# A change to a kernel

A Trainium2 kernel in raw Bass for eight cores. Each change is traced through the code before it is run; then its result is given, and at the end why.

## The inputs

From the reference program:

~~~python
D_MODEL = 2048
BATCH = 2
SEQ = 4096
DEPTH = 1
CHUNK = 64
N_MEM = 256
EPS = 1e-6
NEG = -1e30
MLA_HEADS = 8
MLA_NOPE = 128
MLA_ROPE = 64
MLA_V = 128
MLA_QLORA = 512
MLA_KVLORA = 256
MLA_WIDTH = MLA_HEADS * MLA_V
ROPE_THETA = 10000.0
QUERY_BLOCK = 128
SWA_HEADS = 8
SWA_KV_HEADS = 2
SWA_HEAD_DIM = 64
SWA_WIDTH = SWA_HEADS * SWA_HEAD_DIM
SWA_KV_WIDTH = SWA_KV_HEADS * SWA_HEAD_DIM
WINDOW = 128
WINDOW_CHUNKS = WINDOW // CHUNK
SWA_BLOCK = 128
MEM_HEADS = 4
MEM_HEAD_DIM = 128
MEM_WIDTH = MEM_HEADS * MEM_HEAD_DIM
MIX_WIDTH = MLA_WIDTH + SWA_WIDTH + MEM_WIDTH
N_BUCKETS = 32
MAX_DISTANCE = 128
IN_SIZES = (
    MLA_QLORA,
    MLA_KVLORA,
    MLA_ROPE,
    MLA_WIDTH,
    SWA_WIDTH,
    SWA_KV_WIDTH,
    SWA_KV_WIDTH,
    SWA_WIDTH,
    MEM_WIDTH,
    MEM_WIDTH,
)
IN_WIDTH = 4160
kernel_name = "hybrid_mla_swa_sink_memory_block"
def setup_inputs(seed: int = 0) -> dict:
    key = jax.random.key(seed)
    ks = jax.random.split(key, 16)
    f32 = jnp.float32
    def nrm(k, shape, scale):
        return jax.random.normal(k, shape, f32) * scale
    def gain(k, shape):
        return 1.0 + 0.05 * jax.random.normal(k, shape, f32)
    return {
        "x": jax.random.normal(ks[0], (BATCH, SEQ, D_MODEL), f32),
        "mem": jax.random.normal(ks[1], (BATCH, N_MEM, D_MODEL), f32),
        "norm_in": gain(ks[2], (DEPTH, D_MODEL)),
        "w_in": nrm(ks[3], (DEPTH, D_MODEL, IN_WIDTH), D_MODEL ** -0.5),
        "norm_q": gain(ks[4], (DEPTH, MLA_QLORA)),
        "norm_kv": gain(ks[5], (DEPTH, MLA_KVLORA)),
        "w_uq": nrm(ks[6], (DEPTH, MLA_QLORA, MLA_HEADS * (MLA_NOPE + MLA_ROPE)), MLA_QLORA ** -0.5),
        "w_ukv": nrm(ks[7], (DEPTH, MLA_KVLORA, MLA_HEADS * (MLA_NOPE + MLA_V)), MLA_KVLORA ** -0.5),
        "attn_sinks": nrm(ks[8], (DEPTH, SWA_HEADS), 0.5),
        "rel_bias": nrm(ks[9], (N_BUCKETS, SWA_HEADS), 0.5),
        "norm_mem": gain(ks[10], (DEPTH, D_MODEL)),
        "w_mem_kv": nrm(ks[11], (DEPTH, D_MODEL, 2 * MEM_WIDTH), D_MODEL ** -0.5),
        "w_out": nrm(ks[12], (DEPTH, MIX_WIDTH, D_MODEL), MIX_WIDTH ** -0.5),
        "norm_final": gain(ks[13], (D_MODEL,)),
    }
~~~

## The kernel

This version passes the check below. Parts that the changes do not touch are left out, as marked.

~~~python
import contextlib
import numpy as np
import concourse.bass as bass
import concourse.mybir as mybir
from concourse.bass_utils import run_bass_kernel_spmd
F32 = mybir.dt.float32
BF16 = mybir.dt.bfloat16
I32 = mybir.dt.int32
AF = mybir.ActivationFunctionType
ALU = mybir.AluOpType
D = 2048
S = 4096
NB = 2
KB = 1024
SB0 = 16512
SBMAX = 229376
EPS = 1e-6
BIG = 30000.0
MLA_SCALE = 192.0 ** -0.5
MEM_SCALE = 128.0 ** -0.5
C_CQ, C_CKV, C_KPE, C_ZMLA, C_QSWA, C_KSWA, C_VSWA, C_ZSWA, C_QMEM, C_ZMEM = (
    0, 512, 768, 832, 1856, 2368, 2496, 2624, 3136, 3648)
ROLES = ((0, 1344), (1344, 1088), (2432, 896), (3328, 768))
ROLE_OF = (0, 3, 1, 2)
ROLE_AT = (1, 0, 2, 3)
NMAX = 11
SHORT = 30.0
PIN_X, PIN_W, PIN_E, PIN_GV, PIN_O = 0, 32768, 49152, 51200, 51360
def split4(t0, n):
    out = []
    while n > 0:
        k = min(4, n)
        out.append((t0, k))
        t0 += k
        n -= k
    return out
def tiles_of(role):
    t0, n = ROLES[role]
    s = t0 // 128
    return s, (t0 + n + 127) // 128 - s
def units_of(role):
    s, n = tiles_of(role)
    own = split4(s, n) if n != 9 else [(s, 4), (s + 4, 3), (s + 7, 2)]
    rest = split4(0, s)
    if rest:
        rest = [rest[-1]] + rest[:-1]
    return own, rest
TUNE = [(64, 200, 60, 1.7, .12, .5, 202, False), (48, 140, 40, 1.0, .12, .16, 204, False),
        (32, 200, 40, 2.5, .12, .16, 196, False), (48, 200, 60, 1.4, .2, .35, 196, True)]
class Stub:
    def __getitem__(self, k):
        return self
    def rearrange(self, *a, **k):
        return self
    def unsqueeze(self, *a):
        return self
    def to_broadcast(self, *a):
        return self
STUB = Stub()
def bisect_in(l, x):
    k = len(l)
    while k and l[k - 1] > x:
        k -= 1
    l.insert(k, x)
class Buf:
    __slots__ = ("t", "size", "first", "last", "off", "parts", "init", "name", "left", "pin")
class Part:
    __slots__ = ("buf", "w", "r", "bank", "rq", "lw", "lr", "old")
# ... lines 69 to 71 left out
class Prog:
    ENG = ("pe", "act", "dve", "pool", "sp")
    CE = ("pe", "act", "dve", "pool")
    LAT = {"pe": 0.3, "act": 0.2, "dve": 0.2, "pool": 0.25}
    def __init__(self, nc, sems, plan, tag, DB, pins):
        self.pins = pins
        self.nc = nc
        self.sem = sems
        self.plan = plan
        self.tag = tag
        self.DB = DB
        self.all = []
        self.bufs = []
        self.banks = []
    def buf(self, name, shape, dtype, pin=None):
# ... lines 87 to 89 left out
        b.size = (int(np.prod(shape[1:])) * (2 if dtype == BF16 else 4) + 31) // 32 * 32
        b.first = b.last = None
        b.parts = []
        b.init = None
# ... lines 94 to 96 left out
        else:
            b.off = self.plan["off"][len(self.bufs)]
            b.t = self.pins.get(pin)
        if b.t is None:
            b.t = self.nc.alloc_sbuf_tensor_at("%s_%s_%d" % (name, self.tag, len(self.bufs)), list(shape), dtype,
# ... lines 102 to 106 left out
    def part(self, buf, bank=None):
        p = Part()
        p.buf = buf
        p.w, p.r = [], []
        p.bank = bank
        p.rq = None
        p.old = False
        p.lw, p.lr = None, []
        if buf is not None:
            buf.parts.append(p)
        return p
    def new(self, name, shape, dtype, pin=None):
        b = self.buf(name, shape, dtype, pin)
        return b.t, self.part(b)
    def bank(self, n):
        v = len(self.banks)
        if n == 2 and v % 2:
            self.banks.append(None)
            v += 1
        for i in range(n):
            self.banks.append([self.part(None, v + i), n, v])
        return v
    def bpart(self, v):
        return self.banks[v][0]
    def dbk(self, v):
        return STUB if self.plan is None else self.DB[self.plan["bank"][v] // 2]
    def pf(self, v, c0, c1, p0=0, p1=128):
        if self.plan is None:
            return STUB
        b = self.plan["bank"][v]
        o = (b % 2) * 512
        return self.DB[b // 2][p0:p1, o + c0:o + c1]
    def op(self, eng, fn, reads=(), writes=(), cost=0.0, what="", glue=False, prio=0, rows=None):
        o = Op()
        o.i = len(self.all)
        o.eng = {eng: (fn, cost)} if isinstance(eng, str) else eng
        o.reads, o.writes = list(reads), list(writes)
# ... lines 144 to 149 left out
        o.prio = o.i + prio
        self.all.append(o)
        return o
    def dma(self, q, out_ap, in_ap, reads=(), writes=(), mb=1.0, out=False, what="", prio=0):
        o = self.op(q, lambda e: e.dma_start(out=out_ap, in_=in_ap), reads, writes, 0.4 if q == "sp" else 0.6, what,
                    prio=prio)
        o.mb = mb
        o.out = out
        o.load = not reads
    def graph(self):
        for o in self.all:
            o.succ = []
            o.npred = 0
            o.est = {e: 0.0 for e in o.eng}
            o.start = None
        for o in self.all:
            pred = {}
            def add(j):
                pred[j.i] = j
# ... lines 169 to 191 left out
    def schedule(self, limit, pewin, look, lload):
        self.graph()
        n = len(self.all)
        free = {e: 8.0 for e in self.ENG}
        ready = {e: set() for e in self.ENG}
        fifo = {e: [o for o in self.all if o.load and e in o.eng] for e in self.ENG}
        pes = [o for o in self.all if "pe" in o.eng]
        pehead = 0
        bankers = [o for o in self.all if o.banks]
        bankp = 0
        qfree = {"sp": 8.0, "pool": 8.0}
# ... lines 203 to 206 left out
        left = {}
        for o in self.all:
            for v in o.banks:
                left[v] = left.get(v, 0) + 1
        phys = {}
        bfree = [0.0] * 8
# ... lines 213 to 216 left out
        def room(add, when, lim):
            when = max(when, popped)
            if live + add <= lim:
                return when
            need = live + add - lim
            for t, size in gone:
                need -= size
                if need <= 0:
                    return max(when, t)
            return None
        def find(v, when):
# ... lines 228 to 242 left out
            return best
        for o in self.all:
            if o.npred == 0:
                for e in o.eng:
                    ready[e].add(o)
        count = 0
        while count < n:
# ... lines 250 to 254 left out
            mark = pes[pehead].i if pehead < len(pes) else n
            while bankp < len(bankers) and all(v in phys for v in bankers[bankp].banks):
                bankp += 1
            firstb = bankers[bankp].i if bankp < len(bankers) else n
            best = None
            for e in self.ENG:
                cand = []
                for o in ready[e]:
# ... lines 263 to 276 left out
                    if len(o.eng) > 1 and any(max(free[x], o.est[x]) + o.eng[x][1] < fin - 0.01 for x in o.eng):
                        continue
                    add = sum(b.size for b in o.bufs if b.first is None)
                    if add:
                        lim = limit - (0 if o.i <= head else min(24576, 6144 + 256 * (o.i - head)) if o.load else 4096 if o.i < mark + 40 else 8192)
                        if o.load:
                            for q in fifo:
                                for x in fifo[q]:
                                    if x.i >= o.i:
                                        break
                                    lim -= sum(b.size for b in x.bufs if b.first is None)
                        s = room(add, s, lim)
                        if s is None:
# ... lines 290 to 344 left out
            for b in o.bufs:
                b.last = max(b.last or 0.0, o.end)
                if b.left == 0:
                    bisect_in(gone, (b.last, b.size))
            while gone and gone[0][0] <= s:
                popped = gone[0][0]
# ... lines 351 to 362 left out
            if e == "pe":
                nxt = [x for x in self.all[o.i + 1:o.i + 12] if x.glue]
                glued = nxt[0] if o.what == "front" and not o.glue and nxt else None
            for j in o.succ:
                for x in j.est:
                    lat = self.LAT.get(e, 0.0) if x != e else (0.0 if e == "pe" else 0.07)
                    j.est[x] = max(j.est[x], o.end + lat)
                j.npred -= 1
                if j.npred == 0:
                    for x in j.eng:
                        ready[x].add(j)
        order = sorted(range(n), key=lambda i: (self.all[i].start, i))
        bank = {}
        for v in phys:
            for i in range(self.banks[v][1]):
                bank[v + i] = phys[v] + i
        span = max(o.end for o in self.all)
        return dict(order=order, bank=bank, eng=[next(iter(o.eng)) for o in self.all], span=span)
    def layout(self, plan, limit):
        pos = {i: k for k, i in enumerate(plan["order"])}
        first, last = {}, {}
        ids = {id(b): k for k, b in enumerate(self.bufs)}
        for o in self.all:
            for b in o.bufs:
                k = ids[id(b)]
                first[k] = min(first.get(k, 1 << 30), pos[o.i])
                last[k] = max(last.get(k, -1), pos[o.i])
        todo = sorted(first)
        size = [b.size for b in self.bufs]
        best = None
        orders = (lambda i: -size[i] * (last[i] - first[i] + 50), lambda i: (-size[i], first[i]),
                  lambda i: -(last[i] - first[i]), lambda i: (first[i], -size[i]),
                  lambda i: -size[i] * (last[i] - first[i] + 500), lambda i: -size[i] * size[i] * (last[i] - first[i] + 20))
        rnd = np.random.RandomState(7)
        for _ in range(16):
            w = {i: rnd.uniform(0.6, 1.4) * size[i] * (last[i] - first[i] + 100) for i in todo}
            orders += (lambda i, w=w: -w[i],)
        for key in orders:
# ... lines 401 to 407 left out
            for i in sorted((i for i in todo if i not in place), key=key):
                hit = sorted((place[j], place[j] + size[j]) for j in done if first[j] <= last[i] and first[i] <= last[j])
                at = 0
                for lo, hi in hit:
# ... lines 412 to 419 left out
        if best[0] <= limit:
            best = (best[0], self.spread(best[1], first, last, limit))
        plan["off"] = [best[1].get(i, 0) for i in range(len(self.bufs))]
        plan["top"] = best[0]
        return best[0] <= limit
    def spread(self, place, first, last, limit):
        ids = sorted(first)
        b = [self.bufs[i] for i in ids]
        at, size = np.array([place[i] for i in ids]), np.array([x.size for x in b])
        fi, la = np.array([first[i] for i in ids]), np.array([last[i] for i in ids])
        t0, t1 = np.array([x.first for x in b]), np.array([x.last for x in b])
        for _ in range(2):
            for k in sorted(range(len(ids)), key=lambda k: t0[k]):
# ... lines 433 to 448 left out
    def finish(self):
        plan = self.plan
        self.ops = {e: [] for e in self.ENG}
        self.cnt = {e: 0 for e in self.CE}
        self.known = {e: {} for e in self.ENG}
        self.dq = {"sp": 0, "pool": 0}
        self.dcnt = {}
        self.outs = {}
        real = [self.part(None, i) for i in range(8)]
        opened = []
        rows = None
        for i in plan["order"]:
            o = self.all[i]
            e = plan["eng"][i]
            fn = o.eng[e][0]
            reads = [p if p.bank is None else real[plan["bank"][p.bank]] for p in o.reads]
            writes = [p if p.bank is None else real[plan["bank"][p.bank]] for p in o.writes]
            for p in reads + writes:
                b = p.buf
                if b is None or b.init is not None:
                    continue
                ev = ({}, {})
                for x in opened:
                    if x.off < b.off + b.size and b.off < x.off + x.size:
                        for q in x.parts:
                            for d, l in zip(ev, (q.w, q.r)):
                                for k, v in l:
                                    d[k] = max(d.get(k, 0), v)
                b.init = True
                opened.append(b)
                for q in b.parts:
                    q.w, q.r, q.old = list(ev[0].items()), list(ev[1].items()), True
            wl = self._waits(e, reads, writes)
            if e == "pool" and o.mb is None:
                if (o.rows or (None, None)) != (rows or (None, None)) and self.known[e].get(e, 0) < self.cnt[e]:
                    self.known[e][e] = self.cnt[e]
                    wl = [w for w in wl if w[0] != e] + [(e, self.cnt[e])]
                rows = o.rows
            if o.mb is None:
                self.cnt[e] += 1
                ev = (e, self.cnt[e])
                key = e
            else:
                j = self.dq[e] % len(self.sem["q" + e])
                self.dq[e] += 1
                key = ("q" + e, j)
                was = self.dcnt.get(key, 0)
                if was and self.known[e].get(key, 0) < was:
                    self.known[e][key] = was
                    wl.append((key, was))
                self.dcnt[key] = was + 16
                ev = (key, was + 16)
                if o.out:
                    self.outs[key] = was + 16
            self.ops[e].append((wl, fn, key, o.eng[e][1] if o.mb is None else o.mb, o.what))
            for p in reads:
                if p.bank is not None:
                    p.rq = e
                p.r = [x for x in p.r if x[0] != ev[0]] + [ev]
            for p in writes:
                p.w, p.r, p.rq, p.old = [ev], [], None, False
    def _waits(self, eng, reads, writes):
        need = {}
        def add(l):
            for k, v in l:
                if v > need.get(k, 0):
                    need[k] = v
        for p in reads:
            add(p.w)
            if p.bank is not None and p.rq is not None and p.rq != eng:
                add(p.r)
        for p in writes:
            add(x for x in p.w if x[0] != eng or eng == "pool" or p.bank is not None or p.old)
            add(p.r)
        kn = self.known[eng]
        wl = []
        for k, v in need.items():
            if (eng == "pe" and k == "pe") or kn.get(k, 0) >= v:
                continue
            kn[k] = v
            wl.append((k, v))
        return wl
    def semof(self, k):
        return self.sem[k] if isinstance(k, str) else self.sem[k[0]][k[1]]
    def replay(self, eng, handle, a, b):
        for wl, fn, sig, _, _ in self.ops[eng][a:b]:
            for k, v in wl:
                handle.wait_ge(self.semof(k), v)
            fn(handle).then_inc(self.semof(sig), 16 if isinstance(sig, tuple) else 1)
        if eng == "sp" and b is None:
            for k, v in self.outs.items():
                handle.wait_ge(self.semof(k), v)
class Banks:
    def __init__(self, P):
        self.P = P
    def __getitem__(self, v):
        return self.P.bpart(v)
class Role:
    def __init__(self, P, role, dr):
        self.P = P
        self.role = role
        self.dr = dr
        self.s, self.n = tiles_of(role)
        self.NT = ROLES[role][1]
        self.own, self.rest = units_of(role)
        self.units = self.own + self.rest
        self.no = len(self.own)
        self.T = [k * 128 for _, k in self.units]
        a, e = ROLES[role][0], sum(ROLES[role])
        self.qo = [max(0, a - 128 * t) for t, _ in self.own]
        self.TQ = [min(128 * (t + k), e) - max(128 * t, a) for t, k in self.own]
        self.O0 = [sum(self.TQ[:u]) for u in range(self.no)]
        self.xoff = [2048 * sum(self.T[:u]) for u in range(len(self.units))]
        self.PS = Banks(P)
        self.later = []
    def ps1(self):
        return self.P.bank(1)
    def ps2(self):
        return self.P.bank(2)
    def rel(self, *bs):
        pass
    def pf(self, b, c0, c1, p0=0, p1=128):
        return self.P.pf(b, c0, c1, p0, p1)
    def pair(self, b, T):
        return self.P.dbk(b)[:, :].rearrange("p (a b) -> p a b", b=512)[:, :, 0:T]
    def act(self, func, out, in_, reads, writes, n, **kw):
        self.P.op("act", lambda e: e.activation(out=out, in_=in_, func=func, **kw), reads, writes, 0.19 + n / 1200.0)
    def tt(self, op, out, a, b, reads, writes, n, fast=False, pool=False, rows=None):
        fn = lambda e: e.tensor_tensor(out=out, in0=a, in1=b, op=op)
        eng = {"dve": (fn, (n / (2 if fast else 1) + 151) / 960.0)}
        if pool:
            eng["pool"] = (fn, n * 2.4 / 960 + 0.1)
        if pool == "only":
            del eng["dve"]
        self.P.op(eng, fn, reads, writes, rows=rows)
    def stt(self, out, a, sc, b, op0, op1, reads, writes, n):
        self.P.op("dve", lambda e: e.scalar_tensor_tensor(out=out, in0=a, scalar=sc, in1=b, op0=op0, op1=op1),
                  reads, writes, (n + 151) / 960.0)
    def cp(self, out, in_, reads, writes, n, eng="dve"):
        d = {"dve": (lambda e: e.tensor_copy(out=out, in_=in_), (n + 151) / 960.0),
             "act": (lambda e: e.activation(out=out, in_=in_, func=AF.Copy), 0.19 + n / 1200.0)}
        if eng != "both":
            d = {eng: d[eng]}
        self.P.op(d, None, reads, writes)
    def gain(self, out, in_, g, reads, writes, n, pool=True):
        fn = lambda e: e.tensor_scalar(out=out, in0=in_, scalar1=g, scalar2=None, op0=ALU.mult)
        d = {"dve": (fn, (n / 2 + 151) / 960.0),
             "act": (lambda e: e.activation(out=out, in_=in_, func=AF.Copy, scale=g), 0.29 + n / 1200.0)}
        if pool:
            d["pool"] = (fn, n * 3.2 / 960 + 0.1)
        self.P.op(d, None, reads + [self.gvp], writes)
    def mm(self, lst, reads, writes, what="", glue=False):
        def fn(e):
            for out, l, r, s0, s1, _ in lst:
                ins = e.matmul(out, lhsT=l, rhs=r, start=s0, stop=s1, skip_group_check=True)
            return ins
        c = sum(max(x[5], 60) / 2350.0 + 0.0025 for x in lst)
        self.P.op("pe", fn, reads, writes, c, what, bool(glue))
        return c
    def soon(self, k, fn):
        self.later.append([k, fn])
    def job_done(self):
        for x in self.later:
            x[0] -= 1
        while self.later and min(x[0] for x in self.later) <= 0:
            i = next(i for i, x in enumerate(self.later) if x[0] <= 0)
            self.later.pop(i)[1]()
    def flush(self):
        while self.later:
            self.later.pop(0)[1]()
    def merge(self, streams):
# ... lines 620 to 622 left out
        while any(live):
# ... lines 624 to 638 left out
            else:
                if not any(live):
                    break
                idle += 1
                assert idle < 50, "streams wait for each other"
                self.job_done()
    def load_rest(self, u, q0, q1):
        T = self.T[u]
        t, parts = self.x[u]
        src = self.dr["xu"][self.xoff[u] + q0 * 512 * T:self.xoff[u] + q1 * 512 * T]
        ws = [parts[k] for k in range(len(parts)) if q0 * len(parts) <= k * 4 < q1 * len(parts)]
        self.P.dma("pool", t[:, 4 * q0:4 * q1, :].rearrange("p (q k) t -> p q (k t)", k=4),
                   src.rearrange("(q p c) -> p q c", p=128, c=4 * T), writes=ws,
                   mb=(q1 - q0) * T / 512.0, what="x")
    def load_own(self, u, q):
        T = self.T[u]
        pin = PIN_X + q * 8192 if u == 0 else None
        t, p = self.P.new("xs", [128, 4, T], F32, pin)
        o = self.xoff[u] + q * 512 * T
        self.P.dma("pool" if u < 2 else "sp", t[:, :, :].rearrange("p k t -> p (k t)"),
                   self.dr["xu"][o:o + 512 * T].rearrange("(p c) -> p c", c=4 * T),
                   [self.ready[-1][1]] if u > 1 else [], [p], mb=T / 512.0, what="xs")
        self.xs[u, q] = (t, p)
    def scale_own(self, u, q):
        st, sp = self.xs[u, q]
        x, parts = self.x[u]
        for k in range(4):
            kc = 4 * q + k
            self.gain(x[:, kc, :], st[:, k, :], self.g_in[:, kc:kc + 1], [sp], [parts[q]], self.T[u])
    def new_x(self, u, nparts):
        b = self.P.buf("x", [128, 16, self.T[u]], BF16)
        self.x[u] = (b.t, [self.P.part(b) for _ in range(nparts)])
    def xa(self, u, kc):
        return self.x[u][0][:, kc, :]
    def xp(self, u):
        return self.x[u][1]
    def square(self, key, q, src, sp, T):
        P = self.P
        st, stp = P.new("sq", [128, 4, T], BF16)
        self.act(AF.Square, st[:, :, :], src, [sp], [stp], 4 * T)
        if q == 0:
            self.qt[key] = (st, stp)
            return
        qt, qp = self.qt[key]
        self.tt(ALU.add, qt[:, :, :], qt[:, :, :], st[:, :, :], [qp, stp], [qp], 4 * T, True, q < 3)
        if q == 3:
            self.tt(ALU.add, qt[:, 0:2, :], qt[:, 0:2, :], qt[:, 2:4, :], [qp], [qp], 2 * T, True)
    def stat(self, key, T):
        P = self.P
# ... lines 688 to 703 left out
    def group(self, u, c0, b, t0=0, t1=None):
        t1 = self.T[u] if t1 is None else t1
        w, wp = self.wkv[u >= self.no]
        return self.mm([(self.pf(b, 0, t1 - t0), w[:, kc, c0:c0 + 128], self.xa(u, kc)[:, t0:t1], kc == 0,
                         kc == 15, t1 - t0) for kc in range(16)], wp[0:4] + self.xp(u), [self.PS[b]], "kv")
    def latent_a(self, u, p):
        T = self.T[u]
        P = self.P
        s2, s2p = P.new("sq2", [128, 2, T], BF16)
        self.act(AF.Square, s2[:, :, :], self.pair(p, T), [self.PS[p], self.PS[p + 1]], [s2p], 2 * T)
        return s2, s2p
    def latent_b(self, u, p, s2, s2p):
        T = self.T[u]
        P = self.P
# ... lines 718 to 733 left out
    def kpe(self, us):
        P = self.P
# ... lines 736 to 752 left out
        bx, by = P.buf("kpx", [128, Tm], BF16), P.buf("kpy", [128, Tm], BF16)
        u_, w_, x_, y_ = bu.t, bw.t, bx.t, by.t
        up, wp, xp, yp = ([P.part(z) for _ in us] for z in (bu, bw, bx, by))
# ... lines 756 to 776 left out
    def swa_kv(self, u, t0, at):
        b = self.ps1()
        b2 = self.ps1()
        yield self.group(u, 256, b, t0)
        yield self.group(u, 384, b2, t0)
        self.swa_put(u, b, b2, t0, at)
    def swa_put(self, u, b, b2, t0, at):
        P = self.P
        T = self.T[u] - t0
# ... lines 786 to 789 left out
        def tr():
            b = self.ps1()
            n = T // 128
            self.mm([(self.pf(b, i * 128, i * 128 + 128), v_[:, i * 128:i * 128 + 128], self.idb, True, True, 128)
                     for i in range(n)], [vp, self.idbp], [self.PS[b]], "tr")
            self.cp(self.vv[:, at // 128:at // 128 + n, :], self.pf(b, 0, T).rearrange("p (a b) -> p a b", b=128),
                    [self.PS[b]], [self.vvp], T)
            self.rel(b)
        self.soon(1, tr)
    def fetch(self, u):
        if u < self.no:
            self.new_x(u, 4)
            for q in range(4):
                self.load_own(u, q)
        else:
            self.new_x(u, 2)
            self.load_rest(u, 0, 2)
            self.load_rest(u, 2, 4)
    def unit(self, u):
        for q in range(4):
            if u < self.no:
                self.scale_own(u, q)
                self.square(u, q, self.xs[u, q][0][:, :, :], self.xs[u, q][1], self.T[u])
            else:
                x, parts = self.x[u]
                self.square(u, q, x[:, 4 * q:4 * q + 4, :], parts[q // 2], self.T[u])
    def load_w(self):
        if not self.todo:
            return
        kind, c = self.todo.pop(0)
        if kind in ("mk", "mv"):
            src = self.dr["wmk"][c + (4 if kind == "mv" else 0)]
        else:
            src = self.dr["wti"][{"cq": 0, "zA": 4, "zS": 12, "zM": 16, "qs": 20, "qm": 24}[kind] + c]
        w, wp = self.P.new("w", [128, 16, 128], BF16)
        self.P.dma("pool", w[:, :, :].rearrange("p a b -> p (a b)"), src, writes=[wp], what="w")
        self.ready.append((w, wp))
    def proj(self, w, wp, u, what):
        b = self.ps1()
        T, q = self.TQ[u], self.qo[u]
        c = self.mm([(self.pf(b, 0, T), w[:, kc, :], self.xa(u, kc)[:, q:q + T], kc == 0, kc == 15, T) for kc in range(16)],
                    [wp] + self.xp(u), [self.PS[b]], what)
        return b, c
    def cq_norm(self, u):
        P = self.P
# ... lines 835 to 850 left out
    def own_stream(self):
        P = self.P
# ... lines 853 to 900 left out
                    def tr(c=c, v_=v_, vp=vp):
                        b = self.ps1()
                        self.mm([(self.pf(b, i * 128, i * 128 + 128), v_[:, i * 128:i * 128 + 128], self.idb, True, True,
                                  128) for i in range(2)], [vp, self.idbp], [self.PS[b]], "tr")
                        self.cp(self.vmem[0][:, :, c * 128:c * 128 + 128],
                                self.pf(b, 0, 256).rearrange("p (a b) -> p a b", b=128), [self.PS[b]], [self.vmem[1]],
                                256)
                        self.rel(b)
                        if c == 3:
                            self.mem_ready = True
# ... lines 911 to 938 left out
    def gate_of(self, kind, c):
        if kind == "zA":
            p = c // 2
            if p not in self.gA:
                b = self.P.buf("gA", [128, 2, self.NT], BF16)
                self.gA[p] = (b.t, [self.P.part(b) for _ in range(self.no)])
            t, ps = self.gA[p]
            return t[:, c % 2, :], ps
        t, ps = self.gM if kind == "zM" else self.gS
        return t[:, c, :], ps
    def gate_z(self, kind, c, u, z, zp):
        P = self.P
        T = self.TQ[u]
# ... lines 952 to 955 left out
        t, ps = self.gate_of(kind, c)
# ... lines 957 to 962 left out
    def over(self, o, l, T, dst, gp, split):
        P = self.P
        r, rp = P.new("rin", [128, T], F32)
        self.act(AF.Ln, r[:, :], self.pf(l, 0, T), [self.PS[l]], [rp], T)
        self.rel(l)
        self.act(AF.Exp, r[:, :], r[:, :], [rp], [rp], T, scale=-1.0)
        o_, ra = self.pf(o, 0, T), r[:, :]
        if split:
            o_, ra = [x.rearrange("p (a b) -> p a b", b=split) for x in (o_, ra)]
        self.tt(ALU.mult, dst, o_, ra, [self.PS[o], rp], [gp], T)
        self.rel(o)
    def mem_stream(self):
        P = self.P
# ... lines 976 to 980 left out
        for hd in range(4):
            for u in range(self.no):
                T = self.TQ[u]
# ... lines 984 to 997 left out
    def mem_b(self, hd, u, pm, pp, s_, sp):
        T = self.TQ[u]
        l, o = self.ps1(), self.ps1()
        c = self.mm([(self.pf(l, 0, T), self.ones, s_[:, :], True, True, T)] +
                    [(self.pf(o, 0, T), self.vmem[0][:, m, hd * 128:hd * 128 + 128], pm[:, m, :], m == 0, m == 1, T)
                     for m in range(2)], [self.onesp, sp, pp, self.vmem[1]], [self.PS[l], self.PS[o]], "memB")
        t, ps = self.gM
        self.over(o, l, T, t[:, hd, self.O0[u]:self.O0[u] + T], ps[u], 0)
        return c
    def swa_stream(self):
        P = self.P
# ... lines 1009 to 1062 left out
        t, ps = self.gS
# ... lines 1064 to 1066 left out
    def load_up(self):
        P = self.P
        self.wukv = P.new("wukv", [128, 2, 2048], BF16)
        P.dma("pool", self.wukv[0][:, :, :].rearrange("p a b -> p (a b)"), self.dr["wukv"][:, :], writes=[self.wukv[1]],
              mb=2, what="wukv")
        self.wuq = P.new("wuq", [128, 4, 1536], BF16)
        P.dma("pool", self.wuq[0][:, :, :].rearrange("p a b -> p (a b)"), self.dr["wuq"][:, :], writes=[self.wuq[1]],
              mb=3, what="wuq")
        self.csq = P.new("csq", [128, 2, self.NT], F32)
        P.dma("sp", self.csq[0][:, :, :].rearrange("p a b -> p (a b)"),
              self.dr["csq"][0:256 * self.NT].rearrange("(p c) -> p c", c=2 * self.NT), writes=[self.csq[1]], what="csq")
    def up_jobs(self, p):
        P = self.P
# ... lines 1080 to 1090 left out
        def qn(u):
            T = self.TQ[u]
            cq, cqp = self.cqT[u]
            k = self.ps2()
            c = self.mm([(self.pf(k + h, 0, T), wq[:, kc, p * 384 + h * 128:p * 384 + h * 128 + 128], cq[:, kc, :], kc == 0,
                          kc == 3, T) for h in range(2) for kc in range(4)], [wqp, cqp], [self.PS[k], self.PS[k + 1]], "qn")
            self.cp(self.Q[p][0][:, :, self.O0[u]:self.O0[u] + T], self.pair(k, T), [self.PS[k], self.PS[k + 1]],
                    [self.Q[p][1][u]], 2 * T, "both")
            self.rel(k, k + 1)
            return c
        def qp(u):
            T = self.TQ[u]
# ... lines 1103 to 1118 left out
        def kg(u):
            T = self.T[u]
            kv, kvp = self.kvn[u]
            k = self.ps2()
            c = self.mm([(self.pf(k + h, 0, T), wk[:, kc, p * 512 + h * 128:p * 512 + h * 128 + 128], kv[:, kc, :], kc == 0,
                          kc == 1, T) for h in range(2) for kc in range(2)], [wkp, kvp], [self.PS[k], self.PS[k + 1]], "kg")
            o = sum(self.T[:u])
            self.cp(self.KV[p][0][:, :, o:o + T], self.pair(k, T), [self.PS[k], self.PS[k + 1]], [self.KV[p][1][u]], 2 * T,
                    "both")
            self.rel(k, k + 1)
            return c
        def vg(u):
            T = self.T[u]
# ... lines 1132 to 1152 left out
        tiles = []
# ... lines 1154 to 1183 left out
    def attention(self):
        P = self.P
        steps = []
        for p in range(4):
            for b in range(self.no):
                st = self.steps_of(b)
                for i, (ps, cols, whole) in enumerate(st):
                    steps.append(dict(p=p, b=b, ps=ps, cols=cols, whole=whole, first=(i == 0), last=(i == len(st) - 1)))
        per = len(steps) // 4
        n_ = len(steps)
        jobs = []
        DLY = 3
# ... lines 1196 to 1221 left out
    def front(self, st, flip):
        P = self.P
# ... lines 1224 to 1231 left out
        for u, tile, o, c0, w, _ in st["ps"]:
            o_ = sum(self.T[:u])
            kcol = slice(tile * 128, tile * 128 + 128)
            lc = tile * 128 - o_
# ... lines 1236 to 1256 left out
        for u, tile, o, c0, w, dg in st["ps"]:
# ... lines 1258 to 1262 left out
    def sums(self, st):
        P = self.P
        key = (st["p"], st["b"])
        W = self.TQ[st["b"]]
        pb, pbp = st["pb"]
        lv = self.tree.setdefault(key, [[], []])
        if key not in self.acc:
# ... lines 1270 to 1272 left out
        def first(x, xp, y, yp, w):
            self.tt(ALU.add, a[:, :, 0:w], x[:, :, 0:w], y[:, :, 0:w], [xp, yp], [ap], 2 * w)
            used[0] = True
        def add(x, xp, lo, w, c0):
            self.tt(ALU.add, a[:, :, c0:c0 + w], a[:, :, c0:c0 + w], x[:, :, lo:lo + w], [xp, ap], [ap], 2 * w)
        def whole(x, xp):
            if used[0] and held:
                add(*held.pop(0), 0, cols, 0)
            elif len(held) == 2:
                first(*held.pop(0), *held.pop(0), cols)
            held.append((x, xp))
        def piece(x, xp, lo, w, c0):
            if used[0]:
                return add(x, xp, lo, w, c0)
            used[0] = True
            h, hp = held.pop(0)
            self.tt(ALU.add, a[:, :, c0:c0 + w], h[:, :, c0:c0 + w], x[:, :, lo:lo + w], [hp, xp], [ap], 2 * w)
            for l, r in ((0, c0), (c0 + w, W)):
                if r > l:
                    self.cp(a[:, :, l:r], h[:, :, l:r], [hp], [ap], 2 * (r - l))
        def rest():
            for l in (1, 0):
                for x, xp in lv[l]:
                    whole(x, xp)
                lv[l] = []
# ... lines 1298 to 1325 left out
        else:
            w_ = self.wcols.get(key, W)
            if w_ > W or not (used[0] or held):
                cols = w_
                rest()
                fold(w_)
            for u, tile, o, c0, w, _ in st["ps"]:
                if not used[0] and not held:
                    assert c0 == 0 and w == W
                    self.cp(a[:, :, 0:w], pb[:, :, o:o + w], [pbp], [ap], 2 * w)
                    used[0] = True
                else:
                    piece(pb, pbp, o, w, c0)
        if st["last"]:
            cols = self.wcols.get(key, W)
            rest()
            fold(cols)
# ... lines 1343 to 1356 left out
    def back(self, st):
        P = self.P
# ... lines 1359 to 1365 left out
        for i, (u, tile, o, c0, w, _) in enumerate(st["ps"]):
            for h in range(2):
                lst.append((self.pf(ob + h, c0, c0 + w), V[:, tile, h * 128:h * 128 + 128], pb[:, h, o:o + w],
                            st["first"] and i == 0, st["last"] and i == len(st["ps"]) - 1, w))
        rd = list(dict.fromkeys(Vp[x[0]] for x in st["ps"])) + [pbp]
        self.mm(lst, rd, [self.PS[ob], self.PS[ob + 1]], "back")
        if st["last"]:
            W = self.TQ[bq]
# ... lines 1374 to 1377 left out
    def close(self, p, bq):
        P = self.P
        W = self.TQ[bq]
        h, hp = self.accb.pop((p, bq))
        k = self.ps2()
        self.mm([(self.pf(k + i, 0, W), self.ones, h[:, i, :], True, True, W) for i in range(2)], [self.onesp, hp],
                [self.PS[k], self.PS[k + 1]], "sum")
        r, rp = P.new("rim", [128, 2, W], F32)
        self.act(AF.Ln, r[:, :, :], self.pair(k, W), [self.PS[k], self.PS[k + 1]], [rp], 2 * W)
        self.act(AF.Exp, r[:, :, :], r[:, :, :], [rp], [rp], 2 * W, scale=-1.0)
        t, ps = self.gA[p]
# ... lines 1389 to 1391 left out
    def load_out(self, i):
        P = self.P
        self.wo.append(P.new("wo", [128, 16, 512], BF16))
        P.dma("pool", self.wo[i][0][:, :, :].rearrange("p a b -> p (a b)"), self.dr["wo"][i], writes=[self.wo[i][1]],
              mb=4, what="wo")
    def load_xo(self, t):
        P = self.P
        if t < len(self.tiles):
            k = self.tiles[t]
            half = k * 128 + 64 == self.NT
            b = P.buf("xo", [128, D // 2 if half else D], F32)
            self.xo[t] = (b.t, [P.part(b) for _ in range(2 if half else 4)])
            src = self.dr["xo"][k]
            P.dma("sp", b.t[:, :], src[0:64, :].rearrange("p (a b) -> (p a) b", a=2) if half else src,
                  writes=self.xo[t][1], mb=.5 if half else 1.0, what="xo")
    def load_fin(self):
        P = self.P
        self.gfin = P.new("gfin", [128, D], F32)
        P.dma("sp", self.gfin[0][:, :], self.dr["gfin"][:, :], writes=[self.gfin[1]], what="gfin")
    def output(self):
        P = self.P
# ... lines 1413 to 1421 left out
        for i, t in enumerate(self.tiles):
            self.load_xo(i + 3)
            x, xp = xo[i]
            last = i == len(self.tiles) - 1
            us = [u for u in range(self.no) if self.O0[u] < t * 128 + 128 and t * 128 < self.O0[u] + self.TQ[u]]
            gates = [r[1][u] for r in rows for u in us]
            if t * 128 + 64 == self.NT:
                self.half_out(t, x, xp, rows, list(dict.fromkeys(gates)))
                continue
            sv, svp = P.new("sv", [128, 8], F32)
            ts = slice(t * 128, t * 128 + 128)
            for ci in range(4):
                b = self.ps1()
                cs = slice(ci * 512, ci * 512 + 512)
                w, wp = self.wo[ci]
                self.mm([(self.pf(b, 0, 512), rows[kc][0][:, ts], w[:, kc, :], kc == 0, kc == 15, 512) for kc in range(16)],
                        [wp] + list(dict.fromkeys(gates)), [self.PS[b]], "out")
                self.tt(ALU.add, x[:, cs], self.pf(b, 0, 512), x[:, cs], [self.PS[b], xp[ci]], [xp[ci]], 512)
                jk, jp = P.new("junk", [128, 512], F32)
                self.act(AF.Square, jk[:, :], x[:, cs], [xp[ci]], [jp, svp], 512, accum_out=sv[:, ci:ci + 1])
                if last:
                    self.tt(ALU.mult, x[:, cs], x[:, cs], gf[:, cs], [xp[ci], gfp], [xp[ci]], 512)
            P.op("dve", lambda e, sv=sv: e.tensor_reduce(out=sv[:, 4:5], in_=sv[:, 0:4], op=ALU.add,
                                                         axis=mybir.AxisListType.X), [svp], [svp], 0.2)
            self.act(AF.Ln, sv[:, 5:6], sv[:, 4:5], [svp], [svp], 1, bias=EPS, scale=1.0 / D)
            self.act(AF.Exp, sv[:, 6:7], sv[:, 5:6], [svp], [svp], 1, scale=-0.5)
            for k in range(4 if last else 2):
                w = 512 if last else 1024
                cs = slice(k * w, k * w + w)
                ps = xp[k:k + 1] if last else xp[2 * k:2 * k + 2]
                if last:
                    o, op = P.new("xl", [128, w], F32)
                    self.gain(o[:, :], x[:, cs], sv[:, 6:7], ps + [svp], [op], w, False)
                else:
                    o, op = x[:, cs], ps
                    self.stt(x[:, cs], x[:, cs], sv[:, 6:7], gf[:, cs], ALU.mult, ALU.mult, ps + [svp, gfp], ps, w)
                P.dma("sp", self.dr["out"][ts, cs], o[:, :] if last else o, reads=[op] if last else ps, mb=w / 2048.0, out=True,
                      what="out")
    def half_out(self, t, x, xp, rows, gates):
        P = self.P
        gf, gfp = self.gfin
        ts = slice(t * 128, t * 128 + 64)
        sv, svp = P.new("sv", [128, 8], F32)
        for ci in range(2):
            b = self.ps1()
            lst = []
            for kc in range(16):
                for h in range(2):
                    lst.append((self.pf(b, 0, 512, 64 * h, 64 * h + 64), rows[kc][0][:, ts], self.wo[ci + 2 * h][0][:, kc, :],
                                kc == 0, kc == 15, 256))
            self.mm(lst, [self.wo[ci][1], self.wo[ci + 2][1]] + gates, [self.PS[b]], "out")
            cs = slice(ci * 512, ci * 512 + 512)
            self.tt(ALU.add, x[:, cs], self.pf(b, 0, 512), x[:, cs], [self.PS[b], xp[ci]], [xp[ci]], 512)
            jk, jp = P.new("junk", [128, 512], F32)
# ... lines 1476 to 1491 left out
    def head(self):
        P = self.P
        T = self.T[0]
# ... lines 1495 to 1497 left out
        be = P.buf("wpe", [128, 16, 64], BF16, PIN_E)
# ... lines 1499 to 1537 left out
    def rest_weights(self):
        P = self.P
        bw = P.buf("wkr", [128, 16, 512], BF16)
        be = P.buf("wpr", [128, 16, 64], BF16)
        wp = [P.part(bw) for _ in range(4)] + [P.part(be)]
        w, parts = self.wkv[0]
        for kc in range(16):
            self.gain(bw.t[:, kc, :], w[:, kc, :], self.g_in[:, kc:kc + 1], [parts[kc // 4]], [wp[kc // 4]], 512)
        self.tt(ALU.mult, be.t[:, :, :], self.wpe[0][:, :, :], self.g_in.unsqueeze(2).to_broadcast([128, 16, 64]),
                [parts[4], self.gvp], [wp[4]], 1024, False, True)
        self.wkv.append((bw.t, wp))
        self.wpe.append(be.t)
    def kv_stream(self):
# ... lines 1551 to 1555 left out
        for u in range(1, nu):
            own = u < self.no
            T = self.T[u]
# ... lines 1559 to 1580 left out
            if own:
                self.swa_put(u, bs[2], bs[3], 0, 128 * (self.s > 0) + sum(self.T[:u]))
            elif u == self.no:
                yield from self.swa_kv(u, T - 128, 0)
# ... lines 1585 to 1595 left out
    def first_jobs(self):
        while not (self.kv_end and self.up_ready):
            yield None
        for j in self.up_jobs(0):
            yield j()
    def run(self):
        P = self.P
# ... lines 1603 to 1606 left out
        self.kpi = 0
        n = (self.NT + 127) // 128
        self.tiles = list(range(n)) if self.NT % 128 == 0 else list(range(n - 3)) + [n - 1, n - 3, n - 2]
        self.own_done = self.mem_ready = self.mem_done = self.qs_ready = self.swa_done = self.pred = False
        self.kv_end = self.own_end = self.up_ready = False
# ... lines 1612 to 1620 left out
        for k, c, us in self.order:
            if (k, c) not in self.todo:
                self.todo.append((k, c))
        self.left = {x: sum(len(us) for k, c, us in self.order if (k, c) == x) for x in self.todo}
        self.wt, self.first = {}, 0
        self.ready = []
        self.xs, self.xo = {}, {}
        self.head()
        kv = self.kv_stream()
        to = 28 * self.NT / 512.0 * 3.45 + 14
        tk = 10.0 * sum(self.T[self.no:]) / 512.0
        f, m, w = TUNE[self.role][3:6]
        self.merge([[kv, max(0.15, f * tk / to)], [self.own_stream(), 1.0], [self.mem_stream(), m],
# ... lines 1634 to 1637 left out
    def memory(self):
        P = self.P
        self.xm, self.xmp = P.new("xm", [128, 16, 256], BF16)
        for q in range(4):
            st, sp = P.new("xms", [128, 4, 256], F32)
            P.dma("sp", st[:, :, :].rearrange("p a b -> p (a b)"), self.dr["xm"][:, q * 1024:q * 1024 + 1024], [self.gate0], [sp],
                  mb=.5, what="xm")
            for k in range(4):
                kc = 4 * q + k
                self.gain(self.xm[:, kc, :], st[:, k, :], self.g_mem[:, kc:kc + 1], [sp], [self.xmp], 256)
            self.square("m", q, st[:, :, :], sp, 256)
    def consts(self):
        P = self.P
# ... lines 1651 to 1663 left out
        self.cp(hf[:, :], hi[:, :], [hip], [hfp], 512)
        self.tt(ALU.mult, hf[:, :], hf[:, :], hm[:, :], [hfp, hmp], [hfp], 512)
        self.snk, self.snkp = P.new("snk", [4, 512], BF16)
        self.tt(ALU.subtract, sk[:, :], sk[:, :], hf[:, :], [skp, hfp], [skp], 512)
        self.cp(self.snk[:, :], sk[:, :], [skp], [self.snkp], 512)
def build():
    nc = bass.Bass("TRN2", target_bir_lowering=False)
    es = contextlib.ExitStack()
    def din(name, shape, dtype=F32):
        return nc.dram_tensor(name, list(shape), dtype, kind="ExternalInput").ap()
    dr = {
        "xu": din("xu", [S * D]), "xm": din("xm", [128, 4096]), "idn": din("idn", [128, 128]),
        "xo": din("xo", [NMAX, 128, D]), "csk": din("csk", [5 * 131072]), "csq": din("csq", [256 * 128 * NMAX]),
        "wkv": din("wkv", [1048576 + 131072]), "wti": din("wti", [28, 128, 2048]), "wmk": din("wmk", [8, 128, 2048]),
        "wuq": din("wuq", [128, 4 * 1536]), "wukv": din("wukv", [128, 2 * 2048]), "wo": din("wo", [4, 128, 16 * 512]),
        "gv": din("gv", [128, 38]), "gfin": din("gfin", [128, D]), "swab": din("swab", [128, 2048]),
        "sinkr": din("sinkr", [4, 512]), "hm": din("hm", [4, 512]), "sel": din("sel", [4, 128]),
    }
    role_d = din("role", [1, 2], I32)
    dr["out"] = nc.dram_tensor("out", [128 * NMAX, D], F32, kind="ExternalOutput").ap()
    DB = [es.enter_context(nc.psum_tensor("psd%d" % i, [128, 1024], F32)) for i in range(4)]
    sems = {e: es.enter_context(nc.semaphore("sem_" + e)) for e in Prog.CE}
    for q in ("sp", "pool"):
        sems["q" + q] = [es.enter_context(nc.semaphore("d%s%d" % (q, i))) for i in range(24)]
    progs, pins = [], {}
    for role in range(4):
        plan = None
        for limit in range(TUNE[role][6], 172, -2):
            P = Prog(nc, sems, None, "r%d" % role, DB, pins)
            Role(P, role, dr).run()
            plan = P.schedule(limit * KB, *TUNE[role][0:3])
            if plan is not None and P.layout(plan, SBMAX - SB0):
                break
        assert plan["top"] <= SBMAX - SB0
        PLANS.append((role, limit, plan["top"], plan["span"]))
        P = Prog(nc, sems, plan, "r%d" % role, DB, pins)
        Role(P, role, dr).run()
        P.finish()
        progs.append(P)
    PROGS[:] = progs
    blk = es.enter_context(nc.Block())
    for P in progs:
        for e, k in FIRST.items():
            assert [o[4] for o in P.ops[e][:k]] == [o[4] for o in progs[0].ops[e][:k]] and not any(o[0] for o in P.ops[e][:k])
    def body(e, eng):
        n = FIRST.get(eng, 0)
        at = e.alloc_register("at_" + eng)
        e.reg_load(at, role_d[0:1, 0:1])
        progs[0].replay(eng, e, 0, n)
        with e.If_lt(at, 2):
            with e.If_eq(at, 0):
                progs[ROLE_AT[0]].replay(eng, e, n, None)
            with e.Else():
                progs[ROLE_AT[1]].replay(eng, e, n, None)
        with e.Else():
            with e.If_eq(at, 2):
                progs[ROLE_AT[2]].replay(eng, e, n, None)
            with e.Else():
                progs[ROLE_AT[3]].replay(eng, e, n, None)
    @blk.sync
    def _(e):
        body(e, "sp")
    @blk.gpsimd
    def _(e):
        body(e, "pool")
    @blk.scalar
    def _(e):
        body(e, "act")
    @blk.vector
    def _(e):
        body(e, "dve")
    @blk.tensor
    def _(e):
        body(e, "pe")
    es.close()
    return nc
FIRST = {"sp": 1, "pool": 10}
PLANS = []
PROGS = []
def _t5_bucket(rel):
    nb = 16
    max_exact = 8
    bucket = np.where(rel > 0, nb, 0)
    n = np.abs(rel)
    nf = np.maximum(n, 1).astype(np.float32)
    large = max_exact + (np.log(nf / max_exact) / np.log(128 / max_exact) * (nb - max_exact)).astype(np.int32)
    large = np.minimum(large, nb - 1)
    return bucket + np.where(n < max_exact, n, large)
_NC_CACHE = {}
def _tile_rows(w):
    return w.reshape(w.shape[0] // 128, 128, w.shape[1]).transpose(1, 0, 2)
def _prepare(x, mem, norm_in, w_in, norm_q, norm_kv, w_uq, w_ukv, attn_sinks, rel_bias,
# ... lines 1756 to 1794 left out
    bias = rb[_t5_bucket(rel)]
    dq = (kj[None, :] // 64) - (qi[:, None] // 64)
    valid = (dq >= 0) & (dq <= 2)
    bias = np.where(valid[:, :, None], bias, f32(-BIG))
    swab = ca(bias.transpose(1, 2, 0).reshape(2, 128, 8, 128).transpose(1, 0, 2, 3)).reshape(128, 2048)
# ... lines 1800 to 1812 left out
    for core in range(8):
# ... lines 1814 to 1821 left out
        for t0, k in own + rest:
            tok = np.arange(t0 * 128, (t0 + k) * 128)
            toks.append(tok)
            T = k * 128
# ... lines 1826 to 1830 left out
        for i in range(0, len(toks), 2):
            us = toks[i:i + 2]
            T = max(len(t) for t in us)
# ... lines 1834 to 1845 left out
        in_maps.append({
            "xu": xu, "xm": xm, "idn": np.eye(128, dtype=f32), "xo": xo, "csk": csk, "csq": csq,
            "wkv": wkv, "wti": wti, "wmk": wmk, "wuq": wuq, "wukv": wukv, "wo": wo, "gv": gvv, "gfin": gfin,
            "swab": swab, "sinkr": sinkr, "hm": hm, "sel": sel, "role": np.array([[ROLE_AT.index(role), 0]], np.int32),
        })
        meta.append((b, own_tok))
    return in_maps, meta
def kernel(x, mem, norm_in, w_in, norm_q, norm_kv, w_uq, w_ukv, attn_sinks, rel_bias,
           norm_mem, w_mem_kv, w_out, norm_final):
    in_maps, meta = _prepare(x, mem, norm_in, w_in, norm_q, norm_kv, w_uq, w_ukv, attn_sinks, rel_bias,
                             norm_mem, w_mem_kv, w_out, norm_final)
    if "nc" not in _NC_CACHE:
        _NC_CACHE["nc"] = build()
    res = run_bass_kernel_spmd(_NC_CACHE["nc"], in_maps, core_ids=list(range(8)))
    out = np.zeros((NB, S, D), np.float32)
    for core in range(8):
        b, own_tok = meta[core]
        out[b, own_tok] = res.results[core]["out"][:len(own_tok)]
    return out
~~~

## The check

Each version is built for the chip and then run in the instruction-level simulator with its race detector on. The run must end, and the outputs must be finite and agree with the reference within bounds. A version can fail by a data race, a semaphore race, a deadlock, NaN or inf, wrong values, a read of memory that it has not written, or a refusal by the build. The simulator fills memory that was never written with NaN and refuses most reads of bytes that still belong to an earlier tile.

## Change 1, to the kernel above

~~~diff
--- before.py
+++ after.py
@@ -22,8 +22,9 @@
     0, 512, 768, 832, 1856, 2368, 2496, 2624, 3136, 3648)
 ROLES = ((0, 1344), (1344, 1088), (2432, 896), (3328, 768))
 ROLE_OF = (0, 3, 1, 2)
-ROLE_AT = (1, 0, 2, 3)
+ROLE_AT = (3, 0, 2, 1)
 NMAX = 11
+NOUT = 24
 SHORT = 30.0
 PIN_X, PIN_W, PIN_E, PIN_GV, PIN_O = 0, 32768, 49152, 51200, 51360
 def split4(t0, n):
@@ -489,9 +490,10 @@
                 ev = (e, self.cnt[e])
                 key = e
             else:
-                j = self.dq[e] % len(self.sem["q" + e])
-                self.dq[e] += 1
-                key = ("q" + e, j)
+                key = ("out", len(self.outs))
+                if not o.out:
+                    key = ("q" + e, self.dq[e] % len(self.sem["q" + e]))
+                    self.dq[e] += 1
                 was = self.dcnt.get(key, 0)
                 if was and self.known[e].get(key, 0) < was:
                     self.known[e][key] = was
@@ -535,9 +537,6 @@
             for k, v in wl:
                 handle.wait_ge(self.semof(k), v)
             fn(handle).then_inc(self.semof(sig), 16 if isinstance(sig, tuple) else 1)
-        if eng == "sp" and b is None:
-            for k, v in self.outs.items():
-                handle.wait_ge(self.semof(k), v)
 class Banks:
     def __init__(self, P):
         self.P = P
@@ -1445,10 +1444,11 @@
                                                          axis=mybir.AxisListType.X), [svp], [svp], 0.2)
             self.act(AF.Ln, sv[:, 5:6], sv[:, 4:5], [svp], [svp], 1, bias=EPS, scale=1.0 / D)
             self.act(AF.Exp, sv[:, 6:7], sv[:, 5:6], [svp], [svp], 1, scale=-0.5)
-            for k in range(4 if last else 2):
-                w = 512 if last else 1024
+            four = sum(k * 128 + 64 != self.NT for k in self.tiles[i:]) <= NOUT // 2 - len(self.tiles)
+            for k in range(4 if four else 2):
+                w = 512 if four else 1024
                 cs = slice(k * w, k * w + w)
-                ps = xp[k:k + 1] if last else xp[2 * k:2 * k + 2]
+                ps = xp[k:k + 1] if four else xp[2 * k:2 * k + 2]
                 if last:
                     o, op = P.new("xl", [128, w], F32)
                     self.gain(o[:, :], x[:, cs], sv[:, 6:7], ps + [svp], [op], w, False)
@@ -1685,6 +1685,7 @@
     sems = {e: es.enter_context(nc.semaphore("sem_" + e)) for e in Prog.CE}
     for q in ("sp", "pool"):
         sems["q" + q] = [es.enter_context(nc.semaphore("d%s%d" % (q, i))) for i in range(24)]
+    sems["out"] = [es.enter_context(nc.semaphore("out%d" % i)) for i in range(NOUT)]
     progs, pins = [], {}
     for role in range(4):
         plan = None
@@ -1720,6 +1721,10 @@
                 progs[ROLE_AT[2]].replay(eng, e, n, None)
             with e.Else():
                 progs[ROLE_AT[3]].replay(eng, e, n, None)
+        if eng == "sp":
+            assert all(P.outs == {("out", i): 16 for i in range(NOUT)} for P in progs)
+            for x in sems["out"]:
+                e.wait_ge(x, 16)
     @blk.sync
     def _(e):
         body(e, "sp")
~~~

### Trace

1. The diff, hunk by hunk.
   - Constants: `ROLE_AT` becomes `(3, 0, 2, 1)`, and `NOUT = 24` is new.
   - `finish`: an output DMA takes key `("out", len(self.outs))`. Other DMAs keep the rotation through 24 semaphores.
   - `replay`: the closing waits of SP over `self.outs` go.
   - `output`: `four` replaces `last` in choosing four 512-column stores or two 1024-column stores, and so which parts of `xp` are named.
   - `build`: 24 semaphores `out0` to `out23` are added.
   - `body`: for SP, an assertion on every program's `outs`, then 24 waits for 16 after the role branches.

2. Role selection. Register value 0 now replays `progs[3]`, 1 replays `progs[0]`, 2 replays `progs[2]`, and 3 replays `progs[1]`. The new tuple is not its own inverse as the old one was, so does the host use the right direction? It sends `ROLE_AT.index(role)`: role 3 gives 0, role 0 gives 1, role 2 gives 2, role 1 gives 3. Indexing the tuple with each of these returns the same role. The common prefix still comes from `progs[0]`, guarded by the `FIRST` assertion. Input packing and program agree.

3. Number of stores per role. `NT` is 1344, 1088, 896 and 768, so `n = (self.NT + 127) // 128` gives 11, 9, 7 and 6 tiles. Roles 0 and 1 have a half tile, because 10·128+64 = 1344 and 8·128+64 = 1088. The threshold `NOUT // 2 - len(self.tiles)` is 1, 3, 5 and 6.
   - Role 0: the order is 0..7, 10, 8, 9. At i = 0 there are 10 full tiles left, above 1. At i = 8 the half tile leaves through `continue`. At i = 9 two remain, so two stores. At i = 10 one remains, so four stores. Full tiles give 9·2 + 4 = 22.
   - Role 1: the order is 0..5, 8, 6, 7, with eight full tiles. The count of those left falls to 3 at i = 5. The tiles at i = 5, 7 and 8 take four stores, and the five earlier ones take two: 10 + 12 = 22.
   - Role 2: seven full tiles, counts 7, 6, 5, ...; two tiles with two stores and five with four: 24.
   - Role 3: counts start at 6, so all six tiles take four: 24.

4. Do roles 0 and 1 reach 24? That needs two stores out of `half_out`. Its closing lines are left out, so their number cannot be confirmed. The threshold formula counts every tile as two stores, the half tile included, which fits two. A different number would be refused at the new assertion, or by an index past 23 in `semof`. Nothing printed shows a different number.

5. Semaphore key. For the first output, `len(self.outs)` is 0, `was` is 0, the event is `(("out", 0), 16)`, and `self.outs[key] = was + 16` records it. The next output sees length 1, and the last sees 23. A non-output DMA overwrites the key before use and advances `dq`. No key of the new family occurs twice, so no wait for an earlier use is needed, and every value is exactly 16. The dict equality ignores insertion order, so differing schedules do not break it.

6. Can a wait on an output semaphore pass early? The Trainium skill's DMA page says that only the full count of 16 means that all data landed, and warns about two DMAs in flight on one semaphore. Here each semaphore receives the increments of a single DMA on the core's chosen path. `then_inc(self.semof(sig), 16 ...)` sees a tuple key, so the increment is 16. A later tenant of an output buffer inherits `q.r` in `finish`, which holds the `("out", i)` event, and `_waits` emits it through `semof`.

7. The removed closing waits. They covered all outputs of one role. The replacement runs after both levels of `If`, on every path, in the SP stream, over all 24 semaphores. Could a role leave one of them unraised and hang SP? The assertion requires `{("out", i): 16}` for all 24 in every program, so a missing store is stopped at build. No output DMA is in the common prefix: that is one SP operation, equal in all roles and without waits, while an output store waits for its producer.

8. Rotation of the other DMAs. Leaving outputs out changes `j` for later SP loads. Before reuse, `if was and self.known[e].get(key, 0) < was` still adds the wait for the previous count. Did a removed wait order anything that `_waits` does not? An output reads its parts, so `add(p.w)` brings in the DVE or ACT producer. A load into the same bytes waits for `q.r` or `q.w`. Data ordering therefore rests on part events and not on the old rotation.

9. The new four-way split on tiles that are not last. For k = 2, `cs` is 1024:1536 and `ps` is `xp[2:3]`. `load_xo` makes four parts for a full tile, and the adds write `x[:, cs]` under `xp[ci]` in the same 512-column ranges, so part and bytes match. The `stt` writes that quarter with `sv[:, 6:7]` and `gf[:, cs]`, waits for the ACT Square that read it, and the store reads the same part.
   Is the final gain applied twice or never? The early multiply by `gf` is still under `if last`, and the `stt` that contains `gf` is under the matching else. Since `last` always implies a count of 1, which is within every threshold, the last tile keeps its four 512-wide `xl` tiles. The four stores cover columns 0 to 2048 once.

10. Legality and space. The `stt` keeps its engine, operands and dtype with a shorter free size. No buffer is added, since `xl` is still made for the last tile alone. The generator's `k` is local to the expression and does not disturb the store loop. Semaphores named in `build` number 4 + 48 + 24 = 76; the Trainium skill's overview gives 256 per core. Both passes of `Role.run` compute `four` from the same `tiles`, so the plan and the final program have equal operation lists.

11. Forecast. The riskiest new access is the unconditional wait on all 24 output semaphores. The `all(P.outs == ...)` assertion closes it, with counts of 24, 24, and 22 plus the half tile twice. The remaining doubt is the unprinted store count in `half_out`, where a mismatch would be a build refusal. The printed lines point to a pass.

Verdict before the run: it passes the check (chance of passing: 90 in 100).

### Result

The version passed the check. It also gave the right result on a Trainium2 chip.

## Why change 1 passed

A near version failed with a semaphore race:

~~~text
SemaphoreRace: Activation (I-7190) waits for semaphore $152 outs >= 32, which can be met by SP (I-3263) (incremented it to 16), SP (I-3265) (incremented it to 32) and also by SP (I-3263) (incremented it to 16), SP (I-3265) (incremented it to 32), SP (I-3270) (incremented it to 48), SP (I-3272) (incremented it to 64), SP (I-3278) (incremented it to 96): on hardware the wait may pass after either.
~~~

From that version to this one:

~~~diff
--- before.py
+++ after.py
@@ -491,10 +491,10 @@
                 key = e
             else:
-                key = ("out", 0)
+                key = ("out", len(self.outs))
                 if not o.out:
                     key = ("q" + e, self.dq[e] % len(self.sem["q" + e]))
                     self.dq[e] += 1
                 was = self.dcnt.get(key, 0)
-                if was and not o.out and self.known[e].get(key, 0) < was:
+                if was and self.known[e].get(key, 0) < was:
                     self.known[e][key] = was
                     wl.append((key, was))
@@ -1686,5 +1686,5 @@
     for q in ("sp", "pool"):
         sems["q" + q] = [es.enter_context(nc.semaphore("d%s%d" % (q, i))) for i in range(24)]
-    sems["out"] = [es.enter_context(nc.semaphore("outs"))]
+    sems["out"] = [es.enter_context(nc.semaphore("out%d" % i)) for i in range(NOUT)]
     progs, pins = [], {}
     for role in range(4):
@@ -1723,6 +1723,7 @@
                 progs[ROLE_AT[3]].replay(eng, e, n, None)
         if eng == "sp":
-            assert all(P.outs == {("out", 0): 16 * NOUT} for P in progs)
-            e.wait_ge(sems["out"][0], 16 * NOUT)
+            assert all(P.outs == {("out", i): 16 for i in range(NOUT)} for P in progs)
+            for x in sems["out"]:
+                e.wait_ge(x, 16)
     @blk.sync
     def _(e):
~~~

The place most easily broken is the completion count of the output stores, because later work, not only the closing wait, depends on it. A store reads its buffer, so its event enters `p.r`. In `finish` a buffer placed over the same bytes inherits those events, and `_waits` makes its first writer wait on that key and value.

The line that keeps this right is `key = ("out", len(self.outs))`. With `self.outs[key] = was + 16`, each store gets its own semaphore, whose only increments on the chosen path come from that one DMA, so a wait for 16 can be met in one way.

The near version used `key = ("out", 0)` and exempted outputs from the reuse wait by `not o.out`. Many stores then raised one semaphore with no reuse wait to order their completions. The message shows it: Activation waits for `outs >= 32`, which the stores I-3263 and I-3265 should meet, while I-3270, I-3272 and I-3278 may add to the same count. The Activation instruction is likely the first writer of a buffer over a stored one's bytes. The rule comes from the message and from the Trainium skill's DMA page: two DMAs in flight on one semaphore can fill each other's count.

The trace in hindsight. The forecast was right. Step 6 decided it: one DMA per output semaphore, and a later tenant's wait on that event, which is likely the wait the near version's message names. Step 5 supplies the unique keys. The recount of step 3 holds: 22, 22, 24 and 24 stores, with 2·11+2, 2·9+6, 2·7+10 and 2·6+12 all equal to 24 under the formula. Step 10's 4 + 48 + 24 = 76 holds.

Step 4 rested on the left-out end of `half_out`; the build's success under the assertion settles that it issues two stores in roles 0 and 1.

To carry over. When output DMAs in this kind of generator move to other semaphores, check that each waited value, including waits inherited by later tenants of the buffer, can be met only by the increments it counts: one semaphore per DMA in flight is enough, and on a shared semaphore each increment that the wait does not count must be ordered after the wait or after the increments it counts.
